# A change to a kernel

A Trainium2 kernel in Tile for eight cores. Each change is traced through the code before it is run; then its result is given, and at the end why.

## The inputs

From the reference program:

~~~python
D_MODEL = 1024
BATCH = 1
SEQ = 128
DEPTH = 1
DEC_BATCH = 1
DEC_SEQ = 1024
PAST_LEN = 128
GRID_W = 64
F_WIDTH = D_MODEL
F_GROUPS = 4
F_GROUP_W = F_WIDTH // F_GROUPS
D_INNER = 2 * D_MODEL
SSD_HEAD_DIM = 64
SSD_HEADS = D_INNER // SSD_HEAD_DIM
SSD_GROUPS = 8
D_STATE = 128
CONV_K = 3
CONV_DIM = D_INNER + 2 * SSD_GROUPS * D_STATE
CHUNK = 128
EPS = 1e-6
IN_WIDTH = 2 * F_WIDTH + D_INNER + CONV_DIM + 2 * SSD_HEADS + 2 * D_MODEL
kernel_name = "hybrid_fnet_ssd_prefix_diffusion_step"
_drawn_inputs = setup_float32
def setup_float32(seed: int = 0) -> dict:
    key = jax.random.key(0)
    ks = jax.random.split(key, 26)
    nrm = lambda k, shape, s: jax.random.normal(k, shape, jnp.float32) * s
    def dt_bias(k):
        u = jax.random.uniform(k, (DEPTH, SSD_HEADS), jnp.float32)
        dt0 = jnp.exp(u * (math.log(0.1) - math.log(0.001)) + math.log(0.001))
        return dt0 + jnp.log(-jnp.expm1(-dt0))
    st_shape = (DEC_BATCH, DEPTH, SSD_HEADS, SSD_HEAD_DIM, D_STATE)
    return {
        "x_prompt": nrm(ks[0], (BATCH, SEQ, D_MODEL), 1.0),
        "x_sample": nrm(ks[1], (DEC_BATCH, DEC_SEQ, D_MODEL), 1.0),
        "c": nrm(ks[2], (DEC_BATCH, D_MODEL), 1.0),
        "state_ssd_fwd": nrm(ks[3], st_shape, 0.05),
        "state_ssd_bwd": nrm(ks[4], st_shape, 0.05),
        "c_ctx": nrm(ks[5], (D_MODEL,), 1.0),
        "ada_w": nrm(ks[6], (DEPTH, D_MODEL, 3 * D_MODEL), 0.5 * D_MODEL ** -0.5),
        "ada_b": nrm(ks[7], (DEPTH, 3 * D_MODEL), 0.02),
        "pre_norm_w": 1.0 + nrm(ks[8], (DEPTH, D_MODEL), 0.1),
        "post_norm_w": 1.0 + nrm(ks[9], (DEPTH, D_MODEL), 0.1),
        "w_in": nrm(ks[10], (DEPTH, D_MODEL, IN_WIDTH), D_MODEL ** -0.5),
        "conv_w": nrm(ks[11], (DEPTH, CONV_K, CONV_DIM), CONV_K ** -0.5),
        "conv_b": nrm(ks[12], (DEPTH, CONV_DIM), 0.02),
        "dt_bias_fwd": dt_bias(ks[13]),
        "dt_bias_bwd": dt_bias(ks[14]),
        "a_log_fwd": jnp.log(jax.random.uniform(ks[15], (DEPTH, SSD_HEADS), jnp.float32, 1.0, 16.0)),
        "a_log_bwd": jnp.log(jax.random.uniform(ks[16], (DEPTH, SSD_HEADS), jnp.float32, 1.0, 16.0)),
        "d_skip": 1.0 + nrm(ks[17], (DEPTH, SSD_HEADS), 0.1),
        "ssd_norm_w": 1.0 + nrm(ks[18], (DEPTH, D_INNER), 0.1),
        "fnet_w": nrm(ks[19], (DEPTH, F_WIDTH, F_WIDTH), F_WIDTH ** -0.5),
        "w_branch_f": nrm(ks[20], (DEPTH, F_WIDTH, D_MODEL), F_WIDTH ** -0.5),
        "w_branch_s": nrm(ks[21], (DEPTH, D_INNER, D_MODEL), D_INNER ** -0.5),
        "w_out": nrm(ks[22], (DEPTH, D_MODEL, D_MODEL), D_MODEL ** -0.5),
    }
def setup_float32(seed=0):
    import zlib
    import numpy as np
    out = dict(_drawn_inputs(seed))
    spreads = {}
    factors = {}
    for name, (base, spread) in spreads.items():
        noise = np.random.default_rng([zlib.crc32(name.encode()), seed]).standard_normal(out[name].shape)
        drawn = base * np.exp(spread * noise) if base else spread * noise
        out[name] = __import__('jax').numpy.asarray(drawn.astype(out[name].dtype))
    for name, factor in factors.items():
        out[name] = (out[name] * factor).astype(out[name].dtype)
    return out
def setup_inputs():
    return {k: jnp.asarray(v).astype(jnp.bfloat16) for k, v in setup_float32(0).items()}
~~~

## The kernel

This version passes the check below.

~~~python
import numpy as np
import ml_dtypes
import concourse.bass as bass
from concourse import mybir
from concourse.libnrt import PhysicalAddress, get_dma_mask_from_physical, logical_to_physical_core_id
F32 = mybir.dt.float32
BF = mybir.dt.bfloat16
ACT = mybir.ActivationFunctionType
OP = mybir.AluOpType
GROUPS = [list(range(8))]
EPS = 1e-6
ENG = mybir.EngineType
def input_shard_spec():
    return {}
def _bf(a):
    return np.ascontiguousarray(a).astype(ml_dtypes.bfloat16)
def _tables():
    i = np.arange(128)
    ident = np.eye(128)
    le = (i[:, None] <= i[None, :]).astype(np.float64)
    ge = (i[:, None] >= i[None, :]).astype(np.float64)
    gt = (i[:, None] > i[None, :]).astype(np.float64)
    lt = (i[:, None] < i[None, :]).astype(np.float64)
    ones = np.ones((128, 128))
    lp = 2 * np.pi * ((i[:, None] * i[None, :]) % 128) / 128
    np_ = 1.0 / np.sqrt(128 * 256)
    consts = np.stack([ident, le, ge, gt, lt, ones, np.cos(lp) * np_, -np.sin(lp) * np_], axis=1)
    w = np.arange(256)
    cs = np.zeros((2, 256, 129))
    for h in range(2):
        k = 64 * h + np.arange(64)
        th = 2 * np.pi * ((w[:, None] * k[None, :]) % 256) / 256
        cs[h, :, 0:64] = np.cos(th)
        cs[h, :, 64] = np.cos(2 * np.pi * ((w * (128 + 64 * h)) % 256) / 256)
        cs[h, :, 65:129] = np.sin(th)
    cs8 = np.stack([cs[g % 2] for g in range(8)])
    t, u = np.arange(1024), np.arange(576)
    th = 2 * np.pi * ((4 * (t // 64)[:, None] * (u // 64)[None, :] + (t % 64)[:, None] * (u % 64)[None, :]) % 64) / 64
    n = 1.0 / 512
    tab = np.stack([np.cos(th) * n, -np.sin(th) * n])
    return _bf(consts), _bf(cs8), _bf(tab)
def kernel(tc, ins, outs):
    nc = tc.nc
    v, a, g, pe, sy = nc.vector, nc.scalar, nc.gpsimd, nc.tensor, nc.sync
    consts_np, cs_np, tab_np = _tables()
    consts_d = nc.inline_tensor(consts_np, name="k_consts")
    cs_d = nc.inline_tensor(cs_np, name="k_cs")
    tab_d = nc.inline_tensor(tab_np, name="k_tab")
    pid = sy.partition_id()
    win = ins["w_in"][0].rearrange("(k p) n -> p k n", p=128)
    ncd = nc.allow_non_contiguous_dma(reason="narrow weight columns")
    with ncd, tc.sbuf_pool(name="sb", bufs=1) as sb, tc.psum_pool(name="ps", bufs=1) as ps:
        def T(shape, name, tag=None, dtype=BF, bufs=1):
            return sb.tile(list(shape), dtype, name=name, tag=tag or name, bufs=bufs)
        def mmt(dtype=F32, shape=(128, 512)):
            return ps.tile(list(shape), dtype, name="mm", tag="mm", bufs=3)
        def tpt(shape):
            return ps.tile(list(shape), BF, name="tp", tag="tp", bufs=1)
        def load(t, src):
            sy.dma_start(out=t, in_=src)
        def gather0(bufs, pieces):
            with tc.collective(replica_groups=GROUPS, shared_outs=bufs, sems=len(pieces), alternate_barrier_sems=True) as cc:
                for arm in tc.SwitchCoreId([ENG.Pool], n=256):
                    rank = arm.logical % 8
                    base = arm.logical - rank
                    phys = [logical_to_physical_core_id(base + r, arm.node_id_4, trn_type="TRN2") for r in range(8)]
                    masks_ = [get_dma_mask_from_physical(p, phys[0]) for p in phys]
                    if rank:
                        pa = PhysicalAddress.from_phys(phys[0])
                        for i, (dst, src, _) in enumerate(pieces):
                            cc.remote_dma(dst(rank), src, remote_sem=cc.sems[i], pid=pa.pnc, routing_id=pa.rid, dma_engine_mask=masks_[rank])
                    else:
                        cc.wait_entry_barrier(synchronizes=bufs)
                        total = sum(bin(m_).count("1") for m_ in masks_[1:])
                        for i, (_, _, buf) in enumerate(pieces):
                            cc.wait_inc(cc.sems[i], total, acquire=[buf])
        cst = T([128, 8, 128], "cst")
        ident = cst[:, 0, :]
        masks = cst[:, 1:3, :]
        ones = cst[:, 5, :]
        hT = T([128, 8, 1152], "hT")
        ada_all = T([128, 8, 6], "ada_all", dtype=F32)
        s1 = T([128, 8, 2], "s1", dtype=F32)
        sh = T([128, 8, 2], "sh", dtype=F32)
        xT = T([128, 4, 1152], "xT")
        xdt = T([128, 9, 2, 256], "xdt")
        Bt = T([128, 9, 128], "Bt")
        sz = T([128, 9, 256], "sz")
        dt = T([128, 9, 8], "dt", dtype=F32)
        da = T([128, 9, 8], "da")
        ecs = T([128, 9, 8], "ecs", dtype=F32)
        cd = T([128, 9, 8], "cd", dtype=F32)
        nh = T([128, 16], "nh", dtype=F32)
        parf = T([128, 64], "parf", dtype=F32)
        v.memset(nh[:], -0.5)
        xall = T([128, 9, 1024], "xall", "A")
        xsrc = [ins["x_sample"][0, 128 * t:128 * t + 128, :] for t in range(8)] + [ins["x_prompt"][0]]
        crow = T([16, 128], "crow")
        load(cst[:, 0:1, :], consts_d[:, 0:1, :])
        load(crow[0:8, :], ins["c"][0].rearrange("(k p) -> k p", p=128))
        load(crow[8:16, :], ins["c_ctx"].rearrange("(k p) -> k p", p=128))
        for t in range(2):
            load(xall[:, t, :], xsrc[t])
        adw = T([128, 8, 384], "adw", "T6")
        load(adw[:], ins["ada_w"][0].rearrange("(k p) n -> p k n", p=128)[:, :, bass.ds(pid * 384, 384)])
        adr = T([3, 128], "adr")
        load(adr[:], ins["ada_b"][0, bass.ds(pid * 384, 384)].rearrange("(j p) -> j p", p=128))
        for t in range(2, 5):
            load(xall[:, t, :], xsrc[t])
        prow = T([34, 128], "prow")
        load(prow[0:8, :], ins["pre_norm_w"][0].rearrange("(k p) -> k p", p=128))
        load(prow[8:16, :], ins["post_norm_w"][0].rearrange("(k p) -> k p", p=128))
        ss = T([128, 9], "ss", dtype=F32)
        rs = T([128, 9], "rs", dtype=F32)
        ms = T([128, 9], "ms", dtype=F32)
        dg = T([128, 9, 128], "dg", "lA")
        def stat(t):
            jk = T([128, 1024], "jk", "T2", bufs=4)
            if t % 2 == 0:
                a.activation(jk[:], xall[:, t, :], ACT.Square, accum_out=ss[:, t:t + 1])
            else:
                v.tensor_tensor_reduce(out=jk[:], in0=xall[:, t, :], in1=xall[:, t, :], scale=1.0, scalar=0.0, op0=OP.mult, op1=OP.add, accum_out=ss[:, t:t + 1])
        def rstd(t0, t1_):
            sl_ = slice(t0, t1_)
            v.tensor_scalar(out=ms[:, sl_], in0=ss[:, sl_], scalar1=1.0 / 1024, scalar2=EPS, op0=OP.mult, op1=OP.add)
            g.tensor_tensor(out=rs[:, sl_], in0=ms[:, sl_], in1=nh[:, 0:t1_ - t0], op=OP.pow)
        def diag(t0, t1_):
            for t in range(t0, t1_):
                v.tensor_scalar(out=dg[:, t, :], in0=ident, scalar1=rs[:, t:t + 1], scalar2=None, op0=OP.mult)
        def xpose(k, t0, t1_, cnd):
            m = mmt()
            for t in range(t0, t1_):
                pe.matmul(m[:, 128 * (t - t0):128 * (t - t0) + 128], lhsT=xall[:, t, 128 * k:128 * k + 128], rhs=dg[:, t, :], start=True, stop=True)
            o = hT[:, k, 128 * t0:128 * t1_]
            i_ = m[:, 0:128 * (t1_ - t0)]
            if k % 2 == 0:
                a.activation(o, i_, ACT.Identity, scale=s1[:, k, cnd:cnd + 1], bias=sh[:, k, cnd:cnd + 1])
            else:
                v.tensor_scalar(out=o, in0=i_, scalar1=s1[:, k, cnd:cnd + 1], scalar2=sh[:, k, cnd:cnd + 1], op0=OP.mult, op1=OP.add)
        raws = {}
        segs = ((0, 512, 1), (512, 512, 513), (1024, 128, 1027))
        def xbc(blk, sg_):
            if sg_ == 0:
                raw = T([128, 1156], "raw", bufs=2)
                v.memset(raw[:, 0:1], 0.0)
                v.memset(raw[:, 1025:1027], 0.0)
                v.memset(raw[:, 1155:1156], 0.0)
                raws[blk] = raw
            lo, n, o = segs[sg_]
            m = mmt()
            for k in range(8):
                pe.matmul(m[:, 0:n], lhsT=wx[:, k, 128 * blk:128 * blk + 128], rhs=hT[:, k, lo:lo + n], start=k == 0, stop=k == 7)
            a.copy(raws[blk][:, o:o + n], m[:, 0:n])
        hrow = T([1, 20], "hrow")
        def late_params():
            tp = tpt((128, 34))
            pe.transpose(tp[:, 0:34], prow[0:34, :], ident[0:34, 0:34])
            v.tensor_copy(out=parf[:, 16:18], in_=tp[:, 16:18])
            v.tensor_scalar(out=parf[:, 18:34], in0=tp[:, 18:34], scalar1=0.5, scalar2=None, op0=OP.mult)
            m = ps.tile([128, 512], F32, name="sc", tag="y", bufs=2)
            pe.matmul(m[:, 0:20], lhsT=ones[0:1, :], rhs=hrow[:], start=True, stop=True)
            v.tensor_copy(out=parf[:, 34:54], in_=m[:, 0:20])
        with tc.manual_schedule(engines={ENG.DVE, ENG.Activation, ENG.PE}):
            th = T([128, 16], "th", dtype=F32)
            cps = tpt((128, 16))
            pe.transpose(cps[:], crow[:], ident[0:16, 0:16])
            a.activation(th[:], cps[:], ACT.Tanh, scale=0.5)
            sc_c = T([128, 2, 8], "sc_c")
            t1 = T([128, 16], "t1", dtype=F32)
            v.scalar_tensor_tensor(out=t1[:], in0=th[:], scalar=1.0, in1=cps[:], op0=OP.add, op1=OP.mult)
            v.tensor_scalar(out=sc_c[:].rearrange("p c k -> p (c k)"), in0=t1[:], scalar1=0.5, scalar2=None, op0=OP.mult)
            stat(0)
            stat(1)
            ap_ = mmt()
            for j in range(3):
                for k in range(8):
                    pe.matmul(ap_[:, 2 * j:2 * j + 2], lhsT=adw[:, k, 128 * j:128 * j + 128], rhs=sc_c[:, :, k], start=k == 0, stop=k == 7)
            tp = tpt((128, 4))
            pe.transpose(tp[:, 0:3], adr[:], ident[0:3, 0:3])
            adb = T([128, 3], "adb", dtype=F32)
            v.tensor_copy(out=adb[:], in_=tp[:, 0:3])
            ada = T([128, 3, 2], "ada", dtype=F32)
            v.tensor_tensor(out=ada[:], in0=ap_[:, 0:6].rearrange("p (j c) -> p j c", j=3), in1=adb[:].unsqueeze(2).broadcast_to([128, 3, 2]), op=OP.add)
            with tc.collective(replica_groups=GROUPS, shared_outs=[ada_all[:]], sems=1) as cc:
                inc = cc.remote_dma_broadcast_einops(ada_all[:], ada[:].rearrange("p j c -> p (j c)"), remote_sem=cc.sems[0], repeat="R p f -> S p R f")
                cc.wait_inc(cc.sems[0], inc, acquire=[ada_all[:]])
            v.tensor_copy(out=xall[:, 5:9, 0:1].rearrange("p t o -> p (t o)"), in_=ada[:].rearrange("p j c -> p (j c)")[:, 0:4])
            wx = T([128, 8, 512], "wx", "T8")
            wdt = T([128, 8, 8], "wdt")
            load(xall[:, 5, :], xsrc[5])
            load(xall[:, 6, :], xsrc[6])
            load(wx[:, :, 256:384], win[:, :, bass.ds(pid * 128 + 6144, 128)])
            load(xall[:, 7, :], xsrc[7])
            load(xall[:, 8, :], xsrc[8])
            load(wx[:, :, 0:256], win[:, :, bass.ds(pid * 256 + 4096, 256)])
            load(wdt[:, :, 0:4], win[:, :, bass.ds(pid * 4 + 8192, 4)])
            load(wdt[:, :, 4:8], win[:, :, bass.ds(pid * 4 + 8224, 4)])
            for o, n in ((0, "dt_bias_fwd"), (4, "dt_bias_bwd"), (8, "a_log_fwd"), (12, "a_log_bwd"), (16, "d_skip")):
                load(hrow[:, o:o + 4], ins[n][:, bass.ds(pid * 4, 4)])
            load(cst[:, 1:8, :], consts_d[:, 1:8, :])
            load(wx[:, :, 384:512], win[:, :, bass.ds(pid * 128 + 7168, 128)])
            load(prow[16:18, :], ins["ssd_norm_w"][0, bass.ds(pid * 256, 256)].rearrange("(b p) -> b p", p=128))
            cw, cb = ins["conv_w"][0], ins["conv_b"][0]
            for b in range(2):
                load(prow[18 + 3 * b:21 + 3 * b, :], cw[:, bass.ds(pid * 256 + 128 * b, 128)])
            load(prow[24:27, :], cw[:, bass.ds(pid * 128 + 2048, 128)])
            load(prow[27:30, :], cw[:, bass.ds(pid * 128 + 3072, 128)])
            load(prow[30:32, :], cb[bass.ds(pid * 256, 256)].rearrange("(b p) -> b p", p=128))
            load(prow[32:33, :], cb[bass.ds(pid * 128 + 2048, 128)].unsqueeze(0))
            load(prow[33:34, :], cb[bass.ds(pid * 128 + 3072, 128)].unsqueeze(0))
            rstd(0, 2)
            stat(2)
            stat(3)
            diag(0, 2)
            rstd(2, 4)
            tp = tpt((128, 16))
            pe.transpose(tp[:, 0:16], prow[0:16, :], ident[0:16, 0:16])
            v.tensor_copy(out=parf[:, 0:16], in_=tp[:, 0:16])
            adv = ada_all[:].rearrange("p r (j c) -> p (r j) c", c=2)
            v.tensor_copy(out=sh[:], in_=adv[:, 0:8, :])
            v.scalar_tensor_tensor(out=s1[:], in0=adv[:, 8:16, :], scalar=1.0, in1=parf[:, 0:8].unsqueeze(2).broadcast_to([128, 8, 2]), op0=OP.add, op1=OP.mult)
            diag(2, 4)
            stat(4)
            for k in range(8):
                xpose(k, 0, 4, 0)
                if k == 3:
                    stat(5)
                    stat(6)
                    rstd(4, 6)
                if k == 5:
                    diag(4, 6)
                    stat(7)
                    stat(8)
                    rstd(6, 9)
            diag(6, 9)
            xbc(2, 0)
            for k in range(8):
                xpose(k, 4, 8, 0)
            xbc(0, 0)
            for k in range(8):
                xpose(k, 8, 9, 1)
            xbc(2, 1)
            xbc(2, 2)
            late_params()
        wz = T([128, 8, 256], "wz", "T4")
        load(wz[:], win[:, :, bass.ds(pid * 256 + 2048, 256)])
        wu = T([128, 8, 256], "wu", "T4a")
        load(wu[:], win[:, :, bass.ds((pid // 2) * 256, 256)])
        cs = T([128, 2, 129], "cs")
        load(cs[:], cs_d[bass.ds(pid, 1), :, :].rearrange("o (b p) n -> p (o b) n", p=128))
        st_in = T([128, 2, 2, 128], "st_in", "st")
        for d, n in enumerate(("state_ssd_fwd", "state_ssd_bwd")):
            load(st_in[:, d], ins[n][0, 0].rearrange("h p n -> (h p) n")[bass.ds(pid * 256, 256), :].rearrange("(b p) n -> p b n", p=128))
        dp = ps.tile([128, 9, 8], F32, name="sc", tag="y", bufs=2)
        for t in range(9):
            for k in range(8):
                pe.matmul(dp[:, t, :], lhsT=hT[:, k, 128 * t:128 * t + 128], rhs=wdt[:, k, :], start=k == 0, stop=k == 7)
        dr = T([128, 9, 8], "dr", dtype=F32)
        v.tensor_tensor(out=dr[:], in0=dp[:], in1=parf[:, 34:42].unsqueeze(1).broadcast_to([128, 9, 8]), op=OP.add)
        nx = T([128, 9, 8], "nx", dtype=F32)
        v.scalar_tensor_tensor(out=nx[:], in0=dr[:], scalar=-1.0, in1=dr[:], op0=OP.mult, op1=OP.min)
        ex = T([128, 9, 8], "ex", dtype=F32)
        a.activation(ex[:], nx[:], ACT.Exp)
        ln = T([128, 9, 8], "ln", dtype=F32)
        a.activation(ln[:], ex[:], ACT.Ln, bias=1.0)
        v.scalar_tensor_tensor(out=dt[:], in0=dr[:], scalar=0.0, in1=ln[:], op0=OP.max, op1=OP.add)
        ea = T([128, 8], "ea", dtype=F32)
        a.activation(ea[:], parf[:, 42:50], ACT.Exp)
        v.scalar_tensor_tensor(out=da[:], in0=dt[:], scalar=-1.0, in1=ea[:].unsqueeze(1).broadcast_to([128, 9, 8]), op0=OP.mult, op1=OP.mult)
        cp = ps.tile([128, 5, 72], F32, name="sc", tag="y", bufs=2)
        daf = da[:].rearrange("p c h -> p (c h)")
        for j, lm in enumerate((1, 2, 5, 3, 4)):
            pe.matmul(cp[:, j, :], lhsT=cst[:, lm, :], rhs=daf, start=True, stop=True)
        cpv = cp[:].rearrange("p j (c h) -> p j c h", h=8)
        edc = T([128, 9, 8], "edc", dtype=F32)
        a.activation(ecs[:, :, 0:4], cpv[:, 0, :, 0:4], ACT.Exp)
        a.activation(ecs[:, :, 4:8], cpv[:, 1, :, 4:8], ACT.Exp)
        a.activation(cd[:], cpv[:, 2], ACT.Exp)
        a.activation(edc[:, :, 0:4], cpv[:, 3, :, 0:4], ACT.Exp)
        a.activation(edc[:, :, 4:8], cpv[:, 4, :, 4:8], ACT.Exp)
        E = T([128, 9, 4, 128], "E")
        for i, c in enumerate((8, 0, 7, 1, 6, 2, 5, 3, 4)):
            rh = T([128, 2, 4, 128], "rh", "T2", bufs=4)
            (v if i % 3 == 0 else g).tensor_tensor(
                out=rh[:], in0=masks.unsqueeze(2).broadcast_to([128, 2, 4, 128]),
                in1=da[:, c, :].rearrange("p (d r) -> p d r", d=2).unsqueeze(3).broadcast_to([128, 2, 4, 128]), op=OP.mult)
            sg = ps.tile([128, 512], F32, name="sg", tag="sg", bufs=1)
            pe.matmul(sg[:], lhsT=cst[:, 3, :], rhs=rh[:, 0].rearrange("p r l -> p (r l)"), start=True, stop=False)
            pe.matmul(sg[:], lhsT=cst[:, 4, :], rhs=rh[:, 1].rearrange("p r l -> p (r l)"), start=False, stop=True)
            a.activation(E[:, c].rearrange("p r l -> p (r l)"), sg[:], ACT.Exp)
        wcols = ((18, 19, 20), (21, 22, 23), (24, 25, 26), (27, 28, 29))
        for blk, sg_ in ((2, -1), (0, 1), (0, 2), (1, 0), (1, 1), (1, 2), (3, 0), (3, 1), (3, 2)):
            if sg_ >= 0:
                xbc(blk, sg_)
            raw = raws[blk]
            if sg_ in (0, 1):
                continue
            w0, w1, w2 = wcols[blk]
            c1 = T([128, 1154], "c1")
            v.tensor_scalar(out=c1[:], in0=raw[:, 0:1154], scalar1=parf[:, w0:w0 + 1], scalar2=parf[:, 30 + blk:31 + blk], op0=OP.mult, op1=OP.add)
            c2 = T([128, 1154], "c2")
            v.scalar_tensor_tensor(out=c2[:], in0=raw[:, 1:1155], scalar=parf[:, w1:w1 + 1], in1=c1[:], op0=OP.mult, op1=OP.add)
            c3 = T([128, 1154], "c3")
            v.scalar_tensor_tensor(out=c3[:], in0=raw[:, 2:1156], scalar=parf[:, w2:w2 + 1], in1=c2[:], op0=OP.mult, op1=OP.add)
            ct = T([128, 1154], "ct", "c1")
            a.activation(ct[:], c3[:], ACT.Tanh)
            for p0, q0, n in ((0, 0, 1024), (1026, 1024, 128)):
                v.scalar_tensor_tensor(out=xT[:, blk, q0:q0 + n], in0=ct[:, p0:p0 + n], scalar=1.0, in1=c3[:, p0:p0 + n], op0=OP.add, op1=OP.mult)
        wuT = T([128, 2, 1024], "wuT", "T4b")
        for b in range(2):
            tp = tpt((128, 8, 128))
            for k in range(8):
                pe.transpose(tp[:, k, :], wu[:, k, 128 * b:128 * b + 128], ident)
            a.copy(wuT[:, b, :], tp[:].rearrange("p k n -> p (k n)"))
        WF = T([128, 8, 129], "WF")
        for k0, n in ((0, 3), (3, 3), (6, 2)):
            m = mmt()
            for k in range(k0, k0 + n):
                o = 129 * (k - k0)
                for b in range(2):
                    pe.matmul(m[:, o:o + 129], lhsT=wuT[:, b, 128 * k:128 * k + 128], rhs=cs[:, b, :], start=b == 0, stop=b == 1)
            v.tensor_copy(out=WF[:, k0:k0 + n, :], in_=m[:, 0:129 * n].rearrange("p (k n) -> p k n", k=n))
        for t2 in (4, 0, 1, 2, 3):
            nt = 2 if t2 < 4 else 1
            m = mmt()
            for tt in range(nt):
                t = 2 * t2 + tt
                for k in range(8):
                    pe.matmul(m[:, 256 * tt:256 * tt + 256], lhsT=hT[:, k, 128 * t:128 * t + 128], rhs=wz[:, k, :], start=k == 0, stop=k == 7)
            a.activation(sz[:, 2 * t2:2 * t2 + nt, :].rearrange("p t n -> p (t n)"), m[:, 0:256 * nt], ACT.Silu)
        s0 = T([128, 2, 256], "s0")
        tp = tpt((128, 4, 128))
        for d in range(2):
            for b in range(2):
                pe.transpose(tp[:, 2 * d + b, :], st_in[:, d, b, :], ident)
        a.copy(s0[:].rearrange("p d n -> p (d n)"), tp[:].rearrange("p b n -> p (b n)"))
        CS = T([128, 2, 8, 256], "CS", "T8")
        dD = T([128, 2, 128], "dD")
        for b in range(2):
            v.tensor_tensor(out=dD[:, b, :].rearrange("p (r q) -> p r q", r=2), in0=ident.rearrange("p (r q) -> p r q", r=2),
                            in1=parf[:, 50 + 2 * b:52 + 2 * b].unsqueeze(2).broadcast_to([128, 2, 64]), op=OP.mult)
        stt = T([128, 4, 128], "stt", "st")
        def heads(ap):
            return ap.rearrange("p d (r q) -> p d r q", r=4)
        def bc64(ap):
            return ap.rearrange("p (d r) -> p d r", d=2).unsqueeze(3).broadcast_to([128, 2, 4, 64])
        for i, c in enumerate((8, 0, 7, 1, 6, 2, 5, 3, 4)):
            tp = tpt((128, 3, 128)) if i % 2 else ps.tile([128, 3, 128], BF, name="sg", tag="sg", bufs=1)
            for b in range(3):
                pe.transpose(tp[:, b, :], xT[:, b, 128 * c:128 * c + 128], ident)
            xv = tp[:, 0:2, :].rearrange("p b (r q) -> p (b r) q", r=2)
            v.tensor_tensor(out=heads(xdt[:, c]), in0=xv.unsqueeze(1).broadcast_to([128, 2, 4, 64]), in1=bc64(dt[:, c, :]), op=OP.mult)
            a.copy(Bt[:, c, :], tp[:, 2, :])
            xw = T([128, 2, 256], "xw", bufs=2)
            g.tensor_tensor(out=heads(xw[:]), in0=heads(xdt[:, c]), in1=bc64(edc[:, c, :]), op=OP.mult)
            st = ps.tile([128, 512], F32, name="yo", tag="yo", bufs=1)
            if c < 8:
                pe.matmul(st[:], lhsT=Bt[:, c, :], rhs=xw[:].rearrange("p d n -> p (d n)"), start=True, stop=True)
                a.copy(CS[:, 0, c, :], st[:, 0:256])
                a.copy(CS[:, 1, 7 - c, :], st[:, 256:512])
            else:
                for d in range(2):
                    for b in range(2):
                        pe.matmul(st[:, 256 * d + 128 * b:256 * d + 128 * b + 128], lhsT=xw[:, d, 128 * b:128 * b + 128], rhs=Bt[:, c, :], start=True, stop=True)
                a.copy(stt[:].rearrange("p b n -> p (b n)"), st[:])
        sd = nc.dram_tensor("s_gather", [8, 128, 512], BF)
        gather0([sd[:, :, :]], [(lambda r: sd[r], stt[:].rearrange("p b n -> p (b n)"), sd[:, :, :])])
        with tc.If(pid == 0):
            for d in range(2):
                for b in range(2):
                    so = outs[2 + d][0, 0].rearrange("(R b r) p n -> b R (r p) n", R=8, b=2)[b]
                    sy.dma_start(out=so[0], in_=stt[:, 2 * d + b, :])
                    sy.dma_start(out=so[1:8], in_=sd[1:8, :, 128 * (2 * d + b):128 * (2 * d + b) + 128])
        cdx = T([128, 2, 8, 4], "cdx", dtype=F32)
        v.tensor_copy(out=cdx[:, 0], in_=cd[:, 0:8, 0:4])
        v.tensor_copy(out=cdx[:, 1], in_=cd[:, 7::-1, 4:8])
        for j in range(7):
            prev = s0[:] if j == 0 else CS[:, :, j - 1, :]
            tm = T([128, 2, 256], "tm", bufs=1)
            v.tensor_tensor(out=heads(tm[:]), in0=heads(prev), in1=cdx[:, :, j, :].unsqueeze(3).broadcast_to([128, 2, 4, 64]), op=OP.mult)
            v.tensor_tensor(out=CS[:, :, j, :], in0=tm[:], in1=CS[:, :, j, :], op=OP.add)
        tab = T([128, 2, 8, 576], "tab", "A")
        for j in range(2):
            load(tab[:, j], tab_d[j].rearrange("(k p) n -> p k n", p=128))
        wg = T([128, 8, 384], "wg")
        for j, o in enumerate((1024, 8256, 9280)):
            load(wg[:, :, 128 * j:128 * j + 128], win[:, :, bass.ds(pid * 128 + o, 128)])
        fw = T([128, 8, 1024], "fw", "W", bufs=3)
        fsrc = ins["fnet_w"][0].rearrange("(q k) n -> k q n", k=256)
        fdst = fw[:].rearrange("p (q h) n -> p q h n", h=2)
        for h in range(2):
            load(fdst[0:64, :, h, :], fsrc[64 * h:64 * h + 64])
            load(fdst[64:65, :, h, :], fsrc[128 + 64 * h:129 + 64 * h])
            load(fdst[65:128, :, h, :], fsrc[193 - 64 * h:256 - 64 * h])
        def big(name, src, tag="W", bufs=3):
            w = T([128, 8, 1024], name, tag, bufs=bufs)
            load(w[:], src.rearrange("(k p) n -> p k n", p=128))
            return w
        wbf = big("wbf", ins["w_branch_f"][0])
        wbs0 = big("wbs0", ins["w_branch_s"][0, 0:1024, :])
        lA = T([128, 9, 128], "lA")
        lB = T([128, 9, 128], "lB")
        for t0 in (0, 3, 6):
            m = mmt()
            for t in range(t0, t0 + 3):
                o = 129 * (t - t0)
                for k in range(8):
                    pe.matmul(m[:, o:o + 129], lhsT=hT[:, k, 128 * t:128 * t + 128], rhs=WF[:, k, :], start=k == 0, stop=k == 7)
            mv = m[:, 0:387].rearrange("p (t n) -> p t n", t=3)
            ts_ = slice(t0, t0 + 3)
            a.copy(lA[:, ts_, 0:65], mv[:, :, 0:65])
            a.copy(lA[:, ts_, 65:128], mv[:, :, 63:0:-1])
            a.copy(lB[:, ts_, 0:64], mv[:, :, 65:129])
            a.activation(lB[:, ts_, 64:65], mv[:, :, 65:66], ACT.Copy, scale=-1.0)
            a.activation(lB[:, ts_, 65:128], mv[:, :, 128:65:-1], ACT.Copy, scale=-1.0)
        f_s = T([128, 8, 144], "f_s", "c1")
        f_r = T([128, 8, 144], "f_r", "c2")
        m = mmt()
        pe.matmul(m[:, 0:128], lhsT=lA[:, 8, :], rhs=cst[:, 6, :], start=True, stop=False)
        pe.matmul(m[:, 0:128], lhsT=lB[:, 8, :], rhs=cst[:, 7, :], start=False, stop=True)
        for t in range(8):
            pe.matmul(m[:, 128:192], lhsT=lA[:, t, :], rhs=tab[:, 0, t, 512:576], start=t == 0, stop=False)
            pe.matmul(m[:, 128:192], lhsT=lB[:, t, :], rhs=tab[:, 1, t, 512:576], start=False, stop=t == 7)
        a.copy(f_s[:, :, 128:144], m[:, 0:128].rearrange("p (s t) -> p s t", s=8))
        a.copy(f_s[:, 4, 64:128], m[:, 128:192])
        mq, mp = mmt(), mmt()
        for t in range(8):
            pe.matmul(mq[:], lhsT=lB[:, t, :], rhs=tab[:, 1, t, 0:512], start=t == 0, stop=t == 7)
        for t in range(8):
            pe.matmul(mp[:], lhsT=lA[:, t, :], rhs=tab[:, 0, t, 0:512], start=t == 0, stop=t == 7)
        q = T([128, 8, 64], "q", "T2", dtype=F32, bufs=4)
        a.copy(q[:].rearrange("p r c -> p (r c)"), mq[:])
        mpr = mp[:].rearrange("p (r c) -> p r c", c=64)
        v.tensor_tensor(out=f_s[:, 0:4, 0:128].rearrange("p s (h c) -> p h s c", h=2), in0=mpr.rearrange("p (h s) c -> p h s c", h=2), in1=q[:].rearrange("p (h s) c -> p h s c", h=2), op=OP.add)
        for so, co_, hi, lo_ in ((slice(4, 8), 0, 4, 0), (slice(5, 8), 64, 7, 4)):
            for co, ci in ((slice(1, 64), slice(63, 0, -1)), (slice(0, 1), slice(0, 1))):
                o = f_s[:, so, co_ + co.start:co_ + co.stop]
                v.tensor_tensor(out=o, in0=mpr[:, hi:lo_:-1, ci], in1=q[:, hi:lo_:-1, ci], op=OP.subtract)
        with tc.collective(replica_groups=GROUPS, shared_outs=[f_r[:]], sems=1) as cc:
            inc = cc.remote_dma_broadcast_einops(f_r[:], f_s[:], remote_sem=cc.sems[0], rearrange="R p S c -> S p R c")
            cc.wait_inc(cc.sems[0], inc, acquire=[f_r[:]])
        wbs1 = big("wbs1", ins["w_branch_s"][0, 1024:2048, :], "A", 1)
        g_s = T([128, 8, 3, 144], "g_s", "T6")
        g_r = T([128, 8, 3, 144], "g_r")
        def gate_unit(j):
            for lo, n in ((0, 512), (512, 512), (1024, 128)):
                m = mmt()
                for k in range(8):
                    pe.matmul(m[:, 0:n], lhsT=wg[:, k, 128 * j:128 * j + 128], rhs=hT[:, k, lo:lo + n], start=k == 0, stop=k == 7)
                if lo < 1024:
                    s_ = 4 * (lo // 512)
                    dst = g_s[:, s_:s_ + 4, j, 0:128].rearrange("p s (h c) -> p h s c", h=2)
                    mv = m[:].rearrange("p (h s c) -> p h s c", h=2, s=4)
                    mv = mv[:, ::-1] if lo else mv
                else:
                    dst = g_s[:, :, j, 128:144]
                    mv = m[:, 0:n].rearrange("p (s t) -> p s t", s=8)
                a.activation(dst, mv, ACT.Silu if j == 0 else ACT.Tanh, scale=1.0 if j == 0 else 0.5)
        def gate_exchange():
            with tc.collective(replica_groups=GROUPS, shared_outs=[g_r[:]], sems=1) as cc:
                inc = cc.remote_dma_broadcast_einops(g_r[:].rearrange("p r j c -> p r (j c)"), g_s[:].rearrange("p r j c -> p r (j c)"), remote_sem=cc.sems[0], rearrange="R p S c -> S p R c")
                cc.wait_inc(cc.sems[0], inc, acquire=[g_r[:]])
        NB = ((0, 3), (3, 3), (6, 2))
        def proj(ws, rhs, evac):
            nk = len(rhs)
            for n0, cnt in NB:
                m = mmt()
                for i in range(cnt):
                    n = n0 + i
                    for k in range(nk):
                        pe.matmul(m[:, 144 * i:144 * i + 144], lhsT=ws(k)[:, 128 * n:128 * n + 128], rhs=rhs[k], start=k == 0, stop=k == nk - 1)
                evac(n0, cnt, m[:, 0:144 * cnt].rearrange("p (n t) -> p n t", n=cnt))
        f1 = T([128, 8, 144], "f1", "c3")
        mf = T([128, 8, 144], "mf", "c1")
        wref = {}
        def fnet_unit():
            proj(lambda k: fw[:, k], [f_r[:, k, :] for k in range(8)],
                 lambda n0, cnt, m: v.tensor_tensor(out=f1[:, n0:n0 + cnt, :], in0=m, in1=g_r[:, n0:n0 + cnt, 0, :], op=OP.mult))
            wref["wo"] = big("wo", ins["w_out"][0])
        def branch_unit():
            proj(lambda k: wbf[:, k], [f1[:, k, :] for k in range(8)],
                 lambda n0, cnt, m: v.scalar_tensor_tensor(out=mf[:, n0:n0 + cnt, :], in0=g_r[:, n0:n0 + cnt, 1, :], scalar=1.0, in1=m, op0=OP.add, op1=OP.mult))
        for j in range(3):
            gate_unit(j)
        gate_exchange()
        gpT = T([128, 8, 2], "gpT")
        v.tensor_tensor(out=gpT[:], in0=adv[:, 16:24, :], in1=parf[:, 8:16].unsqueeze(2).broadcast_to([128, 8, 2]), op=OP.mult)
        gp = T([128, 2, 512], "gp", "T4b")
        for c_ in range(2):
            m = mmt()
            for k in range(4):
                for hf in range(2):
                    pe.matmul(m[64 * hf:64 * hf + 64, 128 * k:128 * k + 128], lhsT=gpT[:, 4 * hf + k, c_:c_ + 1].broadcast_to([128, 64]), rhs=ident, start=True, stop=True)
            a.copy(gp[:, c_, :], m[:])
        fold = T([128, 128], "fold", dtype=F32)
        for h in range(2):
            v.tensor_tensor(out=fold[:, 64 * h:64 * h + 64], in0=ident[:, 0:64], in1=ident[:, 64:128], op=OP.add)
        xown = T([128, 3, 512], "xown", "T6")
        v.memset(xown[:, 2, :], 0.0)
        for hf in range(2):
            cl = slice(512 * hf, 512 * hf + 512)
            load(xown[64 * hf:64 * hf + 64, 0, :], ins["x_sample"][0, bass.ds(pid * 64 + 256, 64), cl])
            load(xown[64 * hf:64 * hf + 16, 2, :], ins["x_prompt"][0, bass.ds(pid * 16, 16), cl])
            load(xown[64 * hf:64 * hf + 64, 1, :], ins["x_sample"][0, bass.ds(pid * 64 + (pid // 4) * 512, 64), cl])
        mt = [T([128, 8, 128], "mtA", "lA"), T([128, 8, 64], "mtB", "lB")]
        v.memset(mt[0][:, :, 80:128], 0.0)
        def branch_s(i):
            N, o, step = ((80, 64, 4), (64, 0, 8))[i]
            for n0 in range(0, 8, step):
                m = mmt()
                for n in range(n0, n0 + step):
                    for k in range(16):
                        pe.matmul(m[:, N * (n - n0):N * (n - n0) + N], lhsT=(wbs0 if k < 8 else wbs1)[:, k % 8, 128 * n:128 * n + 128],
                                  rhs=y_r[i][:, k // 2, k % 2, :], start=k == 0, stop=k == 15)
                t_ = T([128, step, N], "mst", "T1", bufs=2)
                v.scalar_tensor_tensor(out=t_[:], in0=g_r[:, n0:n0 + step, 2, o:o + N], scalar=1.0, in1=m[:, 0:N * step].rearrange("p (n t) -> p n t", n=step), op0=OP.add, op1=OP.mult)
                v.tensor_tensor(out=mt[i][:, n0:n0 + step, 0:N], in0=t_[:], in1=mf[:, n0:n0 + step, o:o + N], op=OP.add)
        y_s = [T([128, 8, 2, 80], "y_sA", "wg"), T([128, 8, 2, 64], "y_sB", "T4a")]
        y_r = [T([128, 8, 2, 80], "y_rA"), T([128, 8, 2, 64], "y_rB", "T4")]
        def y_exchange(i):
            with tc.collective(replica_groups=GROUPS, shared_outs=[y_r[i][:]], sems=1) as cc:
                inc = cc.remote_dma_broadcast_einops(y_r[i][:].rearrange("p r j c -> p r (j c)"), y_s[i][:].rearrange("p r j c -> p r (j c)"), remote_sem=cc.sems[0], rearrange="R p S c -> S p R c")
                cc.wait_inc(cc.sems[0], inc, acquire=[y_r[i][:]])
        yss = T([128, 9], "yss", dtype=F32)
        yms = T([128, 9], "yms", dtype=F32)
        yrs = T([128, 9], "yrs", dtype=F32)
        units = {8: fnet_unit, 2: branch_unit, 5: lambda: y_exchange(0), 6: lambda: branch_s(0), 7: lambda: y_exchange(1)}
        for c in (8, 3, 4, 2, 5, 1, 6, 0, 7):
            cs_ = slice(128 * c, 128 * c + 128)
            yb = ps.tile([128, 384], F32, name="y", tag="y", bufs=2)
            yp, scp = yb[:, 0:256], yb[:, 256:384]
            pe.matmul(scp, lhsT=xT[:, 2, cs_], rhs=xT[:, 3, cs_], start=True, stop=True)
            SF = T([128, 2, 128], "SF", bufs=2)
            v.tensor_tensor(out=SF[:], in0=scp.unsqueeze(1).broadcast_to([128, 2, 128]), in1=masks, op=OP.mult)
            G = T([128, 2, 4, 128], "G", "raw", bufs=2)
            v.tensor_tensor(out=G[:], in0=SF[:].unsqueeze(2).broadcast_to([128, 2, 4, 128]), in1=E[:, c].unsqueeze(1).broadcast_to([128, 2, 4, 128]), op=OP.mult)
            for b in range(2):
                pe.matmul(yp[:, 128 * b:128 * b + 128], lhsT=xT[:, b, cs_], rhs=dD[:, b, :], start=b == 0, stop=False)
            for d in range(2):
                for r in range(4):
                    pe.matmul(yp[:, 64 * r:64 * r + 64], lhsT=G[:, d, r, :], rhs=xdt[:, c, d, 64 * r:64 * r + 64], start=False, stop=(c == 8 and d == 1 and r == 3))
            if c < 8:
                yo = ps.tile([128, 512], F32, name="yo", tag="yo" if c % 2 else "sg", bufs=1)
                pe.matmul(yo[:, 0:256], lhsT=xT[:, 3, cs_], rhs=s0[:, 0, :] if c == 0 else CS[:, 0, c - 1, :], start=True, stop=True)
                pe.matmul(yo[:, 256:512], lhsT=xT[:, 3, cs_], rhs=s0[:, 1, :] if c == 7 else CS[:, 1, 6 - c, :], start=True, stop=True)
                ty = T([128, 2, 256], "ty", bufs=2)
                v.tensor_tensor(out=ty[:].rearrange("p d (r q) -> p (d r) q", r=4), in0=yo[:].rearrange("p (h q) -> p h q", h=8),
                                in1=ecs[:, c, :].unsqueeze(2).broadcast_to([128, 8, 64]), op=OP.mult)
                pe.matmul(yp, lhsT=ident, rhs=ty[:, 0, :], start=False, stop=False)
                pe.matmul(yp, lhsT=ident, rhs=ty[:, 1, :], start=False, stop=True)
            yz = T([128, 256], "yz", bufs=2)
            v.tensor_tensor(out=yz[:], in0=yp, in1=sz[:, c, :], op=OP.mult)
            yj = T([128, 256], "yj", bufs=1)
            a.activation(yj[:], yz[:], ACT.Square, accum_out=yss[:, c:c + 1])
            v.tensor_scalar(out=yms[:, c:c + 1], in0=yss[:, c:c + 1], scalar1=1.0 / 256, scalar2=EPS, op0=OP.mult, op1=OP.add)
            g.tensor_tensor(out=yrs[:, c:c + 1], in0=yms[:, c:c + 1], in1=nh[:, 0:1], op=OP.pow)
            yn = T([128, 256], "yn", bufs=2)
            v.tensor_scalar(out=yn[:], in0=yz[:], scalar1=yrs[:, c:c + 1], scalar2=None, op0=OP.mult)
            tp = tpt((128, 2, 128))
            for b in range(2):
                pe.transpose(tp[:, b, :], yn[:, 128 * b:128 * b + 128], ident)
            for b in range(2):
                ysc = parf[:, 16 + b:17 + b]
                if c == 8:
                    a.activation(y_s[0][:, :, b, 64:80], tp[:, b, :].rearrange("p (s t) -> p s t", s=8), ACT.Copy, scale=ysc)
                else:
                    i_, s_ = (0, 2 * c - 4) if 2 <= c < 6 else (1, 2 * c if c < 2 else 2 * c - 8)
                    a.activation(y_s[i_][:, s_:s_ + 2, b, 0:64], tp[:, b, :].rearrange("p (s t) -> p s t", s=2), ACT.Copy, scale=ysc)
            if c in units:
                units[c]()
        oss = T([128, 3, 3], "oss", dtype=F32)
        wo = wref["wo"]
        def out_tokens(i, lhs):
            m = mmt()
            for k in range(8):
                for hf in range(2):
                    pe.matmul(m[64 * hf:64 * hf + 64, :], lhsT=lhs(k), rhs=wo[:, k, 512 * hf:512 * hf + 512], start=k == 0, stop=k == 7)
            oj = T([128, 512], "oj", "ty", bufs=2)
            a.activation(oj[:], m[:], ACT.Square, accum_out=oss[:, i, 0:1])
            tot = ps.tile([128, 1], F32, name="tot", tag="sg", bufs=1)
            pe.matmul(tot[:], lhsT=fold[:], rhs=oss[:, i, 0:1], start=True, stop=True)
            v.tensor_scalar(out=oss[:, i, 1:2], in0=tot[:], scalar1=1.0 / 1024, scalar2=4 * EPS, op0=OP.mult, op1=OP.add)
            g.tensor_tensor(out=oss[:, i, 2:3], in0=oss[:, i, 1:2], in1=nh[:, 0:1], op=OP.pow)
            t_ = T([128, 512], "ot", "T1", bufs=2)
            v.scalar_tensor_tensor(out=t_[:], in0=m[:], scalar=oss[:, i, 2:3], in1=gp[:, 1 if i == 2 else 0, :], op0=OP.mult, op1=OP.mult)
            res = T([128, 512], "osb%d" % i, "T2", bufs=4)
            v.tensor_tensor(out=res[:], in0=t_[:], in1=xown[:, i, :], op=OP.add)
            return res
        osA = out_tokens(0, lambda k: mt[0][:, k, 0:64])
        osP = out_tokens(2, lambda k: mt[0][:, k, 64:128])
        pb = T([128, 1024], "pb", "T2", bufs=4)
        ob = [T([128, 8, 512], "obA", "hT"), T([128, 8, 512], "obB", "W", bufs=3)]
        gather0([ob[0][:], pb[:]],
                [(lambda r: ob[0][:, r, :], osA[:], ob[0][:])] +
                [((lambda r, hf=hf: pb[16 * r:16 * r + 16, 512 * hf:512 * hf + 512]), osP[64 * hf:64 * hf + 16, :], pb[:]) for hf in range(2)])
        with tc.If(pid == 0):
            for hf in range(2):
                cl = slice(512 * hf, 512 * hf + 512)
                rl = slice(64 * hf, 64 * hf + 64)
                sy.dma_start(out=outs[1][0, 256:320, cl], in_=osA[rl, :])
                sy.dma_start(out=outs[1][0, 320:768, cl].rearrange("(g t) n -> t g n", t=64), in_=ob[0][rl, 1:8, :])
                sy.dma_start(out=outs[0][0, 0:16, cl], in_=osP[64 * hf:64 * hf + 16, :])
            sy.dma_start(out=outs[0][0, 16:128, :], in_=pb[16:128, :])
        branch_s(1)
        osB = out_tokens(1, lambda k: mt[1][:, k, :])
        gather0([ob[1][:]], [(lambda r: ob[1][:, r, :], osB[:], ob[1][:])])
        with tc.If(pid == 0):
            for hf in range(2):
                cl = slice(512 * hf, 512 * hf + 512)
                rl = slice(64 * hf, 64 * hf + 64)
                sy.dma_start(out=outs[1][0, 0:64, cl], in_=osB[rl, :])
                sy.dma_start(out=outs[1][0, 64:256, cl].rearrange("(g t) n -> t g n", t=64), in_=ob[1][rl, 1:4, :])
                sy.dma_start(out=outs[1][0, 768:1024, cl].rearrange("(g t) n -> t g n", t=64), in_=ob[1][rl, 4:8, :])
~~~

## The check

Each version is built for the chip and then run in the instruction-level simulator with its race detector on. The run must end, and the outputs must be finite and agree with the reference within bounds. A version can fail by a data race, a semaphore race, a deadlock, NaN or inf, wrong values, a read of memory that it has not written, or a refusal by the build. The simulator fills memory that was never written with NaN and refuses most reads of bytes that still belong to an earlier tile. Tile gives a tile its slot at its first write; tiles of one tag take their slots in the order in which the code first writes them, while other ready work may be reordered; a deadlock over slots is found when the kernel is built.

## Change 1, to the kernel above

~~~diff
--- before.py
+++ after.py
@@ -115,7 +115,7 @@
         ms = T([128, 9], "ms", dtype=F32)
         dg = T([128, 9, 128], "dg", "lA")
         def stat(t):
-            jk = T([128, 1024], "jk", "T2", bufs=4)
+            jk = T([128, 1024], "jk", "T2", bufs=3)
             if t % 2 == 0:
                 a.activation(jk[:], xall[:, t, :], ACT.Square, accum_out=ss[:, t:t + 1])
             else:
@@ -257,13 +257,7 @@
                 pe.matmul(dp[:, t, :], lhsT=hT[:, k, 128 * t:128 * t + 128], rhs=wdt[:, k, :], start=k == 0, stop=k == 7)
         dr = T([128, 9, 8], "dr", dtype=F32)
         v.tensor_tensor(out=dr[:], in0=dp[:], in1=parf[:, 34:42].unsqueeze(1).broadcast_to([128, 9, 8]), op=OP.add)
-        nx = T([128, 9, 8], "nx", dtype=F32)
-        v.scalar_tensor_tensor(out=nx[:], in0=dr[:], scalar=-1.0, in1=dr[:], op0=OP.mult, op1=OP.min)
-        ex = T([128, 9, 8], "ex", dtype=F32)
-        a.activation(ex[:], nx[:], ACT.Exp)
-        ln = T([128, 9, 8], "ln", dtype=F32)
-        a.activation(ln[:], ex[:], ACT.Ln, bias=1.0)
-        v.scalar_tensor_tensor(out=dt[:], in0=dr[:], scalar=0.0, in1=ln[:], op0=OP.max, op1=OP.add)
+        a.activation(dt[:], dr[:], ACT.Softplus)
         ea = T([128, 8], "ea", dtype=F32)
         a.activation(ea[:], parf[:, 42:50], ACT.Exp)
         v.scalar_tensor_tensor(out=da[:], in0=dt[:], scalar=-1.0, in1=ea[:].unsqueeze(1).broadcast_to([128, 9, 8]), op0=OP.mult, op1=OP.mult)
@@ -279,15 +273,17 @@
         a.activation(edc[:, :, 0:4], cpv[:, 3, :, 0:4], ACT.Exp)
         a.activation(edc[:, :, 4:8], cpv[:, 4, :, 4:8], ACT.Exp)
         E = T([128, 9, 4, 128], "E")
+        masks4 = T([128, 2, 128, 4], "masks4", "T1x")
+        g.tensor_copy(out=masks4[:], in_=masks.unsqueeze(3).broadcast_to([128, 2, 128, 4]))
         for i, c in enumerate((8, 0, 7, 1, 6, 2, 5, 3, 4)):
-            rh = T([128, 2, 4, 128], "rh", "T2", bufs=4)
-            (v if i % 3 == 0 else g).tensor_tensor(
-                out=rh[:], in0=masks.unsqueeze(2).broadcast_to([128, 2, 4, 128]),
-                in1=da[:, c, :].rearrange("p (d r) -> p d r", d=2).unsqueeze(3).broadcast_to([128, 2, 4, 128]), op=OP.mult)
-            sg = ps.tile([128, 512], F32, name="sg", tag="sg", bufs=1)
-            pe.matmul(sg[:], lhsT=cst[:, 3, :], rhs=rh[:, 0].rearrange("p r l -> p (r l)"), start=True, stop=False)
-            pe.matmul(sg[:], lhsT=cst[:, 4, :], rhs=rh[:, 1].rearrange("p r l -> p (r l)"), start=False, stop=True)
-            a.activation(E[:, c].rearrange("p r l -> p (r l)"), sg[:], ACT.Exp)
+            rh = T([128, 2, 128, 4], "rh", "T2", bufs=3)
+            (v if i % 2 == 0 else g).tensor_tensor(
+                out=rh[:], in0=masks4[:],
+                in1=da[:, c, :].rearrange("p (d r) -> p d r", d=2).unsqueeze(2).broadcast_to([128, 2, 128, 4]), op=OP.mult)
+            sg = ps.tile([128, 512], F32, name="sg", tag=("sg", "yo")[i % 2], bufs=1)
+            pe.matmul(sg[:], lhsT=cst[:, 3, :], rhs=rh[:, 0].rearrange("p l r -> p (l r)"), start=True, stop=False)
+            pe.matmul(sg[:], lhsT=cst[:, 4, :], rhs=rh[:, 1].rearrange("p l r -> p (l r)"), start=False, stop=True)
+            a.activation(E[:, c].rearrange("p r l -> p l r"), sg[:].rearrange("p (l r) -> p l r", r=4), ACT.Exp)
         wcols = ((18, 19, 20), (21, 22, 23), (24, 25, 26), (27, 28, 29))
         for blk, sg_ in ((2, -1), (0, 1), (0, 2), (1, 0), (1, 1), (1, 2), (3, 0), (3, 1), (3, 2)):
             if sg_ >= 0:
@@ -327,7 +323,7 @@
                 t = 2 * t2 + tt
                 for k in range(8):
                     pe.matmul(m[:, 256 * tt:256 * tt + 256], lhsT=hT[:, k, 128 * t:128 * t + 128], rhs=wz[:, k, :], start=k == 0, stop=k == 7)
-            a.activation(sz[:, 2 * t2:2 * t2 + nt, :].rearrange("p t n -> p (t n)"), m[:, 0:256 * nt], ACT.Silu)
+            a.copy(sz[:, 2 * t2:2 * t2 + nt, :].rearrange("p t n -> p (t n)"), m[:, 0:256 * nt])
         s0 = T([128, 2, 256], "s0")
         tp = tpt((128, 4, 128))
         for d in range(2):
@@ -363,6 +359,8 @@
                     for b in range(2):
                         pe.matmul(st[:, 256 * d + 128 * b:256 * d + 128 * b + 128], lhsT=xw[:, d, 128 * b:128 * b + 128], rhs=Bt[:, c, :], start=True, stop=True)
                 a.copy(stt[:].rearrange("p b n -> p (b n)"), st[:])
+        szf = sz[:].rearrange("p t n -> p (t n)")
+        a.activation(szf, szf, ACT.Silu)
         sd = nc.dram_tensor("s_gather", [8, 128, 512], BF)
         gather0([sd[:, :, :]], [(lambda r: sd[r], stt[:].rearrange("p b n -> p (b n)"), sd[:, :, :])])
         with tc.If(pid == 0):
@@ -428,7 +426,7 @@
             pe.matmul(mq[:], lhsT=lB[:, t, :], rhs=tab[:, 1, t, 0:512], start=t == 0, stop=t == 7)
         for t in range(8):
             pe.matmul(mp[:], lhsT=lA[:, t, :], rhs=tab[:, 0, t, 0:512], start=t == 0, stop=t == 7)
-        q = T([128, 8, 64], "q", "T2", dtype=F32, bufs=4)
+        q = T([128, 8, 64], "q", "T2", dtype=F32, bufs=3)
         a.copy(q[:].rearrange("p r c -> p (r c)"), mq[:])
         mpr = mp[:].rearrange("p (r c) -> p r c", c=64)
         v.tensor_tensor(out=f_s[:, 0:4, 0:128].rearrange("p s (h c) -> p h s c", h=2), in0=mpr.rearrange("p (h s) c -> p h s c", h=2), in1=q[:].rearrange("p (h s) c -> p h s c", h=2), op=OP.add)
@@ -480,12 +478,10 @@
         def branch_unit():
             proj(lambda k: wbf[:, k], [f1[:, k, :] for k in range(8)],
                  lambda n0, cnt, m: v.scalar_tensor_tensor(out=mf[:, n0:n0 + cnt, :], in0=g_r[:, n0:n0 + cnt, 1, :], scalar=1.0, in1=m, op0=OP.add, op1=OP.mult))
-        for j in range(3):
-            gate_unit(j)
-        gate_exchange()
         gpT = T([128, 8, 2], "gpT")
         v.tensor_tensor(out=gpT[:], in0=adv[:, 16:24, :], in1=parf[:, 8:16].unsqueeze(2).broadcast_to([128, 8, 2]), op=OP.mult)
-        gp = T([128, 2, 512], "gp", "T4b")
+        gpy = T([128, 2304], "gpy", "T4b")
+        gp = gpy[:, 0:1024].rearrange("p (c n) -> p c n", c=2)
         for c_ in range(2):
             m = mmt()
             for k in range(4):
@@ -495,7 +491,7 @@
         fold = T([128, 128], "fold", dtype=F32)
         for h in range(2):
             v.tensor_tensor(out=fold[:, 64 * h:64 * h + 64], in0=ident[:, 0:64], in1=ident[:, 64:128], op=OP.add)
-        xown = T([128, 3, 512], "xown", "T6")
+        xown = T([128, 3, 512], "xown", "T1x")
         v.memset(xown[:, 2, :], 0.0)
         for hf in range(2):
             cl = slice(512 * hf, 512 * hf + 512)
@@ -515,7 +511,7 @@
                 t_ = T([128, step, N], "mst", "T1", bufs=2)
                 v.scalar_tensor_tensor(out=t_[:], in0=g_r[:, n0:n0 + step, 2, o:o + N], scalar=1.0, in1=m[:, 0:N * step].rearrange("p (n t) -> p n t", n=step), op0=OP.add, op1=OP.mult)
                 v.tensor_tensor(out=mt[i][:, n0:n0 + step, 0:N], in0=t_[:], in1=mf[:, n0:n0 + step, o:o + N], op=OP.add)
-        y_s = [T([128, 8, 2, 80], "y_sA", "wg"), T([128, 8, 2, 64], "y_sB", "T4a")]
+        y_s = [gpy[:, 1024:2304].rearrange("p (s b t) -> p s b t", s=8, b=2), T([128, 8, 2, 64], "y_sB", "T4a")]
         y_r = [T([128, 8, 2, 80], "y_rA"), T([128, 8, 2, 64], "y_rB", "T4")]
         def y_exchange(i):
             with tc.collective(replica_groups=GROUPS, shared_outs=[y_r[i][:]], sems=1) as cc:
@@ -524,7 +520,8 @@
         yss = T([128, 9], "yss", dtype=F32)
         yms = T([128, 9], "yms", dtype=F32)
         yrs = T([128, 9], "yrs", dtype=F32)
-        units = {8: fnet_unit, 2: branch_unit, 5: lambda: y_exchange(0), 6: lambda: branch_s(0), 7: lambda: y_exchange(1)}
+        units = {8: [lambda: gate_unit(0)], 3: [lambda: gate_unit(1)], 4: [lambda: gate_unit(2), gate_exchange], 5: [lambda: y_exchange(0)],
+                 1: [fnet_unit], 6: [branch_unit], 0: [lambda: branch_s(0)], 7: [lambda: y_exchange(1)]}
         for c in (8, 3, 4, 2, 5, 1, 6, 0, 7):
             cs_ = slice(128 * c, 128 * c + 128)
             yb = ps.tile([128, 384], F32, name="y", tag="y", bufs=2)
@@ -567,7 +564,8 @@
                     i_, s_ = (0, 2 * c - 4) if 2 <= c < 6 else (1, 2 * c if c < 2 else 2 * c - 8)
                     a.activation(y_s[i_][:, s_:s_ + 2, b, 0:64], tp[:, b, :].rearrange("p (s t) -> p s t", s=2), ACT.Copy, scale=ysc)
             if c in units:
-                units[c]()
+                for u_ in units[c]:
+                    u_()
         oss = T([128, 3, 3], "oss", dtype=F32)
         wo = wref["wo"]
         def out_tokens(i, lhs):
@@ -583,12 +581,12 @@
             g.tensor_tensor(out=oss[:, i, 2:3], in0=oss[:, i, 1:2], in1=nh[:, 0:1], op=OP.pow)
             t_ = T([128, 512], "ot", "T1", bufs=2)
             v.scalar_tensor_tensor(out=t_[:], in0=m[:], scalar=oss[:, i, 2:3], in1=gp[:, 1 if i == 2 else 0, :], op0=OP.mult, op1=OP.mult)
-            res = T([128, 512], "osb%d" % i, "T2", bufs=4)
+            res = T([128, 512], "osb%d" % i, "T2", bufs=3)
             v.tensor_tensor(out=res[:], in0=t_[:], in1=xown[:, i, :], op=OP.add)
             return res
         osA = out_tokens(0, lambda k: mt[0][:, k, 0:64])
         osP = out_tokens(2, lambda k: mt[0][:, k, 64:128])
-        pb = T([128, 1024], "pb", "T2", bufs=4)
+        pb = T([128, 1024], "pb", "T2", bufs=3)
         ob = [T([128, 8, 512], "obA", "hT"), T([128, 8, 512], "obB", "W", bufs=3)]
         gather0([ob[0][:], pb[:]],
                 [(lambda r: ob[0][:, r, :], osA[:], ob[0][:])] +
~~~

### Trace

1. The hunks in order:
- `jk`: tag "T2", `bufs` 4 to 3.
- `nx`, `ex`, `ln` and their four-step chain removed; `dt` comes from one `ACT.Softplus`.
- `masks4` (new, tag "T1x", written on GpSimd); `rh` becomes [128, 2, 128, 4] in three slots; the PSUM tile of the E loop alternates tags "sg" and "yo"; E is written through a permuted view.
- `sz` gets a raw copy; one in-place Silu over 2304 columns comes later.
- `q`, `osb*`, `pb`: "T2" with three slots.
- The three early `gate_unit` calls and `gate_exchange` leave their old place.
- `gp` and `y_s[0]` become views of `gpy` (tag "T4b").
- `xown` moves from "T6" to "T1x".
- `units` becomes lists with a new order.

2. T2 slots. Does every tile of the tag agree? `jk`, `rh`, `q`, `osb%d` and `pb` all say `bufs=3`. Each takes 2048 bytes at most (1024 x 2, 1024 x 2, 512 x 4, 512 x 2, 1024 x 2). First trips: `stat(0)`, `stat(1)`, `stat(2)` take slots 0, 1, 2. `stat(3)` on VectorE takes the slot of `stat(0)` on ScalarE, whose only access is an earlier instruction. No cycle arises inside the manual schedule, because each wait points backwards in the written order.

3. Tail of T2. `osA`, `osP` and `pb` are live together and fill three slots. Can `osB` deadlock? It is first written after `branch_s(1)`. Its slot waits for a release such as that of `osA`, whose last reads are its own `gather0` and the stores under `tc.If(pid == 0)`. Both are written before and neither needs `osB`. `branch_s(1)` uses "T1" and `mm`. The wait ends.

4. Softplus. Is the formula the same? The old chain gave max(dr,0) + ln(1 + exp(-|dr|)), which is softplus(dr). `dr` is fp32 in SBUF, `dt` fp32 in SBUF: legal for ScalarE. `nx`, `ex`, `ln` have no other reader. The Trainium skill's activation page lists common functions with an ellipsis and does not name Softplus, so its presence in enum and simulator is not settled by the printed lines; a remaining risk.

5. E loop shapes. `masks` is [128, 2, 128]; `unsqueeze(3)` to [128, 2, 128, 4] fits `masks4`. GpSimd touches only SBUF here. `da[:, c, :]` becomes [128, 2, 4], then [128, 2, 1, 4], broadcast to [128, 2, 128, 4]. So rh[p,d,l,r] = mask[p,d,l] * da[p,c,d,r]. `rh[:, 0]` flattens to 512 columns with column 4l + r. The result view `(l r) -> p l r` meets `E[:, c].rearrange("p r l -> p l r")`, so column 4l + r lands at E[c, r, l]. For l=1, r=2: column 6 goes to offset 2*128 + 1, as the reader `E[:, c]` expects. Strided bf16 writes go to SBUF, not PSUM. This hunk keeps the values.

6. PSUM. Does the "yo" alternation collide? i=0 uses sg, i=1 yo, i=2 sg, up to i=8 sg. Each tag has one bank and the next tile waits for the ScalarE read. Banks: mm 3, tp 1, y 2, sg 1, yo 1, total 8. The first matmul on each carries `start=True` and only one group is open per bank. The later `st` tile takes "yo" after trip 7. No new bank is needed.

7. `sz`. Who reads it before Silu? The only reader is `yz` in the chunk loop, written after `a.activation(szf, szf, ACT.Silu)`. The copies fill 9*256 = 2304 columns: t2=4 writes tile 8, t2=0..3 write tiles 0..7. The in-place access is element for element on one engine with the tracked dependency. The extra bf16 rounding before Silu is small.

8. `gpy`. Columns 0:1024 are `gp` as [128, 2, 512]; 1024:2304 is 1280 = 8*2*80 for `y_s[0]`. Is all of the second part written before `y_exchange(0)`? c=8 writes 64:80 for every s and b; c=2,3,4,5 write s = 0-1, 2-3, 4-5, 6-7. The order 8, 3, 4, 2, 5 has all five done when c=5 calls the exchange. `wuT`, the earlier "T4b" tile, is last read when WF is made. The exchange reads bytes disjoint from `gp`, and no later tile takes this tag.

9. Moved gates. `gate_unit(0..2)` at c=8, 3, 4 read `wg` and `hT`. `wg` no longer shares its tag with `y_sA`, and `obA`, the next "hT" tile, is first written near the end. `g_s` in "T6" follows `adw` only. All three gate columns are written before `gate_exchange` at c=4. `g_r` is read by `fnet_unit` (c=1), `branch_unit` (c=6) and `branch_s(0)` (c=0), all later in the order 8,3,4,2,5,1,6,0,7. `f1` precedes `mf`, and `mf` precedes `mt`. The collective order stays f, gate, y0, y1 on every core.

10. Weights. `wo` is the fourth "W" tile and takes the slot of `fw`, whose reads end in `fnet_unit`. `wref["wo"]` is set at c=1, before the read after the loop. `obB` waits for an earlier slot such as that of `wbf`, whose reads end at c=6. No circular wait.

11. "T1x". `masks4` is 2048 bytes, `xown` 3072. The `xown` memset waits for the nine E-loop reads. `xown[:, 2]` is zeroed before its narrow loads, as before.

12. Space, per partition, rounding each tile to 32 bytes. Old large items: W 49152, hT 18432, A 18432, xT, xdt and E 9216 each, T8 8192, T2 8192, T6 and g_r 6912 each, wg 6144, T4/T4a/T4b 4096 each, c1-c3 7008, raw 4672, sz 4608; these total about 182688. The remaining smaller tiles add about 28928, giving 211616. Change: T1x +3072, T4b +512, T2 -2048, three removed tiles -864, net +672, giving 212288. The Trainium skill's SBUF page gives about 208 KiB usable. It fits with about 500 bytes left: tight, but under.

13. Weighing. No order, index or value fault was found. The riskiest new access is the exchange reading `gpy[:, 1024:2304]`; the c=2..5 and c=8 writes before `y_exchange(0)` close it. Residual risk lies with the thin space margin, which would show at the build, and Softplus support. The forecast is a pass.

Verdict before the run: it passes the check (chance of passing: 80 in 100).

### Result

The version passed the check.

## Why change 1 passed

A near version deadlocked:

~~~text
concourse.bass_interp.DeadlockException: Deadlock detected!
Tile wo_1877 (needed by I-1878, InstDMACopy from kernel.py::60) is waiting for a slot of tag 'W' of pool 'sb' (bufs=3); all of that tag's slots are held by fw_1295, wbf_1302, wbs0_1304.
Tile y_sA_1493 (needed by I-1527, InstActivation from kernel.py::561) is waiting for a slot of tag 'wg' of pool 'sb' (bufs=1); all of that tag's slots are held by wg_1291.
Tile g_s_1452 (needed by I-1538, InstActivation from kernel.py::456) is waiting for a slot of tag 'T6' of pool 'sb' (bufs=1); all of that tag's slots are held by xown_1482.
[cut]
~~~

From that version to this one (the hunks that bear on the fault; 4 others are left out):

~~~diff
--- before.py
+++ after.py
@@ -481,5 +481,6 @@
         gpT = T([128, 8, 2], "gpT")
         v.tensor_tensor(out=gpT[:], in0=adv[:, 16:24, :], in1=parf[:, 8:16].unsqueeze(2).broadcast_to([128, 8, 2]), op=OP.mult)
-        gp = T([128, 2, 512], "gp", "T4b")
+        gpy = T([128, 2304], "gpy", "T4b")
+        gp = gpy[:, 0:1024].rearrange("p (c n) -> p c n", c=2)
         for c_ in range(2):
             m = mmt()
@@ -491,5 +492,5 @@
         for h in range(2):
             v.tensor_tensor(out=fold[:, 64 * h:64 * h + 64], in0=ident[:, 0:64], in1=ident[:, 64:128], op=OP.add)
-        xown = T([128, 3, 512], "xown", "T6")
+        xown = T([128, 3, 512], "xown", "T1x")
         v.memset(xown[:, 2, :], 0.0)
         for hf in range(2):
@@ -511,5 +512,5 @@
                 v.scalar_tensor_tensor(out=t_[:], in0=g_r[:, n0:n0 + step, 2, o:o + N], scalar=1.0, in1=m[:, 0:N * step].rearrange("p (n t) -> p n t", n=step), op0=OP.add, op1=OP.mult)
                 v.tensor_tensor(out=mt[i][:, n0:n0 + step, 0:N], in0=t_[:], in1=mf[:, n0:n0 + step, o:o + N], op=OP.add)
-        y_s = [T([128, 8, 2, 80], "y_sA", "wg"), T([128, 8, 2, 64], "y_sB", "T4a")]
+        y_s = [gpy[:, 1024:2304].rearrange("p (s b t) -> p s b t", s=8, b=2), T([128, 8, 2, 64], "y_sB", "T4a")]
         y_r = [T([128, 8, 2, 80], "y_rA"), T([128, 8, 2, 64], "y_rB", "T4")]
         def y_exchange(i):
~~~

The easiest place to break was slot lifetime, because the change moves the gate units into the chunk loop, after the tiles that used to reuse their slots.

In the near version `xown` had tag "T6" and was first written before the loop, ahead of `g_s` of the same tag. Its last reads are in `out_tokens`, which needs `branch_s(0)`, which needs `g_r`, which `gate_exchange` fills from `g_s`. So `g_s` waits for `xown` and `xown` waits for `g_s`: the message prints `g_s_1452` waiting on `xown_1482`. That cycle is enough.

`y_sA_1493` waited on `wg_1291`, whose reads are the gate units. Their results cannot leave PSUM while `g_s` has no slot. `wo_1877` waited on `fw_1295` and others, since the `mm` tiles of `fnet_unit` come behind those of the gate units. Both are likely consequences. Whether the shared "wg" tag would stop a build alone was not run.

Two lines remove the waits on "T6" and "wg"; the first breaks the cycle. `xown = T([128, 3, 512], "xown", "T1x")` puts it behind `masks4`, whose reads end in the E loop. `gpy[:, 1024:2304]` gives `y_s[0]` space behind `wuT`, so nothing waits for `wg`.

The rule is the stated one that a slot is taken at first write, and the deadlock message confirms it.

The trace in hindsight. The forecast was right. Step 9 decided it: `wg` no longer shares its tag with `y_sA`, and `g_s` follows `adw` only. Steps 8 and 11 complete it with `gpy` and "T1x".

Step 12 is false in two figures. Its listed large items "total about 182688", but they add to 178592; "The remaining smaller tiles add about 28928", but those come to 33024. The errors of 4096 cancel, so 211616, the net 672 and the new 212288 stand.

The result settles step 4's doubt for the build and simulator: `ACT.Softplus` is accepted and the values agree. It also settles the space margin of step 12. It shows nothing about the values on a chip.

To carry over. When units are moved later past tiles that share a tag with their buffers, list each tag's first writes in the new order and, where the tag has one slot, check that no earlier holder's last read depends on the waiting tile, as `xown` did on `g_s`.
